# A change to a kernel

A Trainium2 kernel in raw Bass. Each change is traced through the code before it is run; then its result is given, and at the end why.

## The inputs

From the reference program:

~~~python
D_MODEL = 1024
BATCH = 1
SEQ = 1024
DEPTH = 1
D_LRU = 1024
LRU_HEADS = 16
LRU_BW = D_LRU // LRU_HEADS
RG_C = 8.0
CONV_K = 4
D_SSD = 1024
SSD_HEAD_DIM = 64
SSD_HEADS = D_SSD // SSD_HEAD_DIM
SSD_GROUPS = 4
SSD_STATE = 128
SSD_CHUNK = 128
SSD_CONV_DIM = D_SSD + 2 * SSD_GROUPS * SSD_STATE
D_MIX = D_LRU + D_SSD
IN_COLS = 2 * D_LRU + D_SSD + SSD_CONV_DIM + SSD_HEADS
MOE_GROUPS = 4
EXPERTS_PER_GROUP = 8
N_EXPERTS = MOE_GROUPS * EXPERTS_PER_GROUP
TOP_K = 2
D_EXPERT = 512
MOE_BLOCK = 128
EPS = 1e-6
kernel_name = "hybrid_rglru_ssd_hmoe_trunk"
~~~

The reference program's inputs, by name, type and shape:

~~~text
x: float32 [1, 1024, 1024]
norm_mix: float32 [1, 1024]
w_in: float32 [1, 1024, 5136]
lru_conv_w: float32 [1, 4, 1024]
lru_conv_b: float32 [1, 1024]
lru_wa: float32 [1, 16, 64, 64]
lru_ba: float32 [1, 16, 64]
lru_wx: float32 [1, 16, 64, 64]
lru_bx: float32 [1, 16, 64]
lru_lambda: float32 [1, 1024]
lru_norm: float32 [1, 1024]
ssd_conv_w: float32 [1, 4, 2048]
ssd_conv_b: float32 [1, 2048]
ssd_dt_bias: float32 [1, 16]
ssd_a_log: float32 [1, 16]
ssd_d: float32 [1, 16]
ssd_norm: float32 [1, 1024]
w_out: float32 [1, 2048, 1024]
norm_ffn: float32 [1, 1024]
w_coarse: float32 [1, 1024, 4]
b_coarse: float32 [1, 4]
w_fine: float32 [1, 4, 1024, 8]
b_fine: float32 [1, 4, 8]
w_gate: float32 [1, 32, 1024, 512]
w_up: float32 [1, 32, 1024, 512]
w_down: float32 [1, 32, 512, 1024]
final_norm: float32 [1024]
~~~

## The kernel

This version passes the check below. Parts that the changes do not touch are left out, as marked.

~~~python
from contextlib import ExitStack
import numpy as np
import concourse.bass as bass
from concourse import mybir
F32 = mybir.dt.float32
F32R = mybir.dt.float32r
I32 = mybir.dt.int32
ALU = mybir.AluOpType
ACT = mybir.ActivationFunctionType
AX_X = mybir.AxisListType.X
P = 128
D = 1024
SEQ = 1024
KT = D // P
TT = SEQ // P
NH = 16
HD = 64
NG = 4
CONV_K = 4
MG, EG = 4, 8
NE = MG * EG
DE = 512
EPS = 1e-6
DT_COL = 5 * D
GR = KT * P // 2
RAW, SPL = 5, 2
B_AT = 4
B_PER = 10
N_GR = B_AT + 8 * B_PER - 2
NR = MG + NE
MAX_OVER = 15
NBLK = NE + MAX_OVER + 1
CH = KT + DE // P
KD = DE // P
HL = 6
GU_AT, DN_AT = KT - CH, KT
DN_LAST = (NE - 1) * CH + KT
OVER_AT = NE * CH
PV_SIZES = dict(norm_mix=8, lru_cw=32, lru_cb=8, lru_ba=8, lru_bx=8, lam=8, lru_norm=8,
                ssd_norm=8, ssd_cw=64, ssd_cb=16, ssd_d=8)
PV = {}
for _n, _s in PV_SIZES.items():
    PV[_n] = sum(PV_SIZES[m] for m in list(PV_SIZES)[:list(PV_SIZES).index(_n)])
NPV = sum(PV_SIZES.values())
class Steps:
    def __init__(self, eng, sem):
        self.eng, self.sem, self.done, self.turn = eng, sem, 0, None
    def link(self, ins):
        ins.then_inc(self.sem, 1)
        self.done += 1
        self.eng.wait_ge(self.sem, self.done if self.turn is None else self.turn + self.done)
    def begin(self, i, per):
        self.turn, self.first, self.per = i * per, self.done, per
    def end(self, trips):
        assert self.done - self.first == self.per, (self.done - self.first, self.per)
        self.turn, self.done = None, self.first + trips * self.per
def link(eng, ins, sem, value):
    ins.then_inc(sem, 1)
    eng.wait_ge(sem, value)
def wait(eng, sem, value):
    if not (isinstance(value, int) and value <= 0):
        eng.wait_ge(sem, value)
def turns(eng, first, count, body, st=None, per=0):
    body(first)
    with eng.Fori(first + 1, first + count - 1) as i:
        if st:
            st.begin(i - (first + 1), per)
        body(i)
    if st:
        st.end(count - 2)
    body(first + count - 1)
def build(nc, a):
    with ExitStack() as ctx:
        def sb(name, shape, dt=F32):
            return ctx.enter_context(nc.sbuf_tensor(name, shape, dt))
        def sem(name):
            return ctx.enter_context(nc.semaphore(name))
        def dram(name, shape):
            return nc.dram_tensor(name, shape, F32).ap()
        acs_d, ea_d = dram("acs_d", [NH, SEQ]), dram("ea_d", [NH, SEQ])
        z_d = dram("z_d", [D, SEQ])
        h2_d, y_d = dram("h2_d", [SEQ, D]), dram("y_d", [2 * SEQ, D])
        ps = ctx.enter_context(nc.psum_tensor("ps", [P, 8, 512], F32))
        def pair(b):
            return ps[:, b:b + 2, :].rearrange("p b n -> p (b n)")
# ... lines 86 to 89 left out
        eps = sb("eps", [P, 2])
# ... lines 91 to 101 left out
        def hold(stack, name, shape, dt=F32):
            return stack.enter_context(nc.sbuf_tensor(name, shape, dt))
        XBC = hold(mixer, "XBC", [P, 16, SEQ])
        HR = hold(mixer, "HR", [P, KT, SEQ])
        def area_of(tile):
            def area(at, *dims):
                n = int(np.prod(dims))
                assert at + n <= tile.shape[1], (at, dims)
                t = tile[:, at:at + n]
                if len(dims) == 2:
                    return t.rearrange("p (a b) -> p a b", b=dims[1])
                if len(dims) == 3:
                    return t.rearrange("p (a b c) -> p a b c", b=dims[1], c=dims[2])
                return t
            return area
        first = ExitStack()
        XH = hold(first, "XH", [P, KT, SEQ], F32R)
        XL = hold(first, "XL", [P, KT, SEQ], F32R)
        tmp = hold(first, "tmp", [P, 8448])
        GH = hold(first, "GH", [P, SPL, GR], F32R)
        GL = hold(first, "GL", [P, SPL, GR], F32R)
        area = area_of(tmp)
        TR, AA, TI, A2, G = (area(1024 * k, D) for k in range(5))
# ... lines 125 to 130 left out
        HF = [HR[:, 2 + k, :].rearrange("p (k n) -> p k n", n=P) for k in range(2)]
        junk = HR[:, 4, :]
        NS = TT * NH
# ... lines 134 to 136 left out
        VR, ACS, EA = HR[0:NH, 6, :], HR[0:NH, 7, :], XBC[0:NH, 15, :]
# ... lines 138 to 140 left out
        YLH = hold(second, "YLH", [P, KT, SEQ], F32R)
        c_lo = hold(second, "c_lo", [P, 8448 + 2 * SPL * GR])
        area = area_of(c_hi)
        XDT, XW, SQL = area(0, D), area(1024, D), area(2048, D)
        BT, SM = area(3072, NG, P), area(3584, NG, P)
        EAB, STATE, YT, SQ = area(4096, KT, P), area(5120, D), area(6144, D), area(7168, D)
        area = area_of(c_lo)
        ZC = [area(1024 * k, KT, P) for k in range(2)]
        L = [area(2048, NH, P), area(8448, NH, P)]
        ACCL, ACCS = area(4096, D), area(5120, D)
        XC = area(6144, 12, P)
        XR = [area(at, 512) for at in (0, 512, 1024, 1536, 4096, 4608, 5120, 5632)]
        H2 = [area(0, D), area(1024, D)]
        H2T = area(4096, KT, P)
        JUNK = area(5120, D)
# ... lines 156 to 159 left out
        YSL = hold(third, "YSL", [P, KT, SEQ], F32R)
        hold(third, "over_x2", [P, KT, SEQ])
        YLL = hold(third, "YLL", [P, KT, SEQ], F32R)
        YSH = hold(third, "YSH", [P, KT, SEQ], F32R)
        LW = hold(third, "LW", [P, 2, KT, 512], F32R)
        hold(third, "over_h2", [P, 2048])
        SW = hold(third, "SW", [P, 2, 2, 512], F32R)
        third.close()
        iota, rowid1 = cst[:, 0:P], cst[:, P:P + 16]
        falling, above = cst[:, P + 16:P + 24], cst[:, P + 24:2 * P + 24]
        ring_dn = sb("ring_dn", [P, KD, D])
        split_b = sb("split_b", [P, 4, D], F32R)
        X2 = sb("X2", [P, TT, D])
        ring_gu = sb("ring_gu", [P, KT, D])
        XB, YB, SGH = sb("XB", [P, D]), sb("YB", [P, D]), sb("SGH", [P, 2 * DE])
        SG, HID = SGH[:, 0:DE], SGH[:, DE:2 * DE]
        XTH, XTL = sb("XTH", [P, D], F32R), sb("XTL", [P, D], F32R)
        HTH, HTL = sb("HTH", [P, DE], F32R), sb("HTL", [P, DE], F32R)
        split_a = sb("split_a", [P, 2, D], F32R)
        late = sb("late", [P, 8, D])
        split_c = sb("split_c", [P, 6, D], F32R)
        stay = sb("stay", [P, 8448 + 2 * SPL * GR - 6 * D])
        ring = [ring_gu[:, j, :] if j < KT else ring_dn[:, j - KT, :] for j in range(CH)]
        parts = [t[:, n, :] for t, m in ((split_a, 2), (split_b, 4), (split_c, 6))
                 for n in range(m)]
        WH, WL = parts[0::2], parts[1::2]
        wr = stay[:, 1536:1536 + KT * NR].rearrange("p (k n) -> p k n", n=NR)
        LG = stay[:, 1824:1824 + TT * NR].rearrange("p (t n) -> p t n", n=NR)
        nrow = stay[:, 2112:2112 + 2 * D + NR]
        const_in, late_in = sem("const_in"), sem("late_in")
        x_in = [sem(f"x_in{t}") for t in range(TT)]
        act_step, dve_step, pool_step = sem("act_step"), sem("dve_step"), sem("pool_step")
        par_done, ones_ready, hrow_in = map(sem, ("par_done", "ones_ready", "hrow_in"))
# ... lines 193 to 199 left out
        g_hi, g_lo, g_used = map(sem, ("g_hi", "g_lo", "g_used"))
        wblk_in, gt_mm, z_out = map(sem, ("wblk_in", "gt_mm", "z_out"))
        tap_u, tap_e, tap_o, u_ready, cv_e, cv_o = map(
            sem, ("tap_u", "tap_e", "tap_o", "u_ready", "cv_e", "cv_o"))
        gate_act, a2_act, m2_ready, sq_act, lru_done, silu_e, silu_o, g_act, lru_g, z_act = map(
            sem, ("gate_act", "a2_act", "m2_ready", "sq_act", "lru_done", "silu_e", "silu_o",
                  "g_act", "lru_g", "z_act"))
        xc_in, ea_in = sem("xc_in"), sem("ea_in")
# ... lines 208 to 224 left out
        ht2_mm, ht2_act, lg_mm, lg_done = map(sem, ("ht2_mm", "ht2_act", "lg_mm", "lg_done"))
        rt = late[:, :, :].rearrange("p a n -> p (a n)")
        at = [0]
        def route_tile(*dims):
            n = int(np.prod(dims))
            t = rt[:, at[0]:at[0] + n]
            at[0] += n
            if len(dims) == 2:
                return t.rearrange("p (a b) -> p a b", b=dims[1])
            if len(dims) == 3:
                return t.rearrange("p (a b c) -> p a b c", b=dims[1], c=dims[2])
            return t
# ... lines 237 to 239 left out
        r_o = [route_tile(TT, EG) for _ in range(2)]
        r_cmax, r_pm, r_gw, r_w1, r_m1, r_m2 = (route_tile(TT) for _ in range(6))
        r_exp = route_tile(TT * (MG + 1))
        r_M = [route_tile(TT, NE) for _ in range(2)]
        r_sum, r_pre, r_tmp = (route_tile(TT, NE) for _ in range(3))
        r_tot, r_cnt, r_nov, r_oinc, r_ost = (route_tile(NE) for _ in range(5))
        r_rk, r_J, r_slot, r_os, r_eid, r_blk, r_g = (route_tile(2 * TT) for _ in range(7))
        r_A = route_tile(2 * TT, P)
        r_B = route_tile(2 * TT, NBLK)
        r_ge = route_tile(16, NE)
        rt_arg, rt_exp, rk_in, rk_mm, ab_in, tab_mm, tab_ready = map(
            sem, ("rt_arg", "rt_exp", "rk_in", "rk_mm", "ab_in", "tab_mm", "tab_ready"))
        wch_in = [sem(f"wch_in{j}") for j in range(CH)]
        hi_made, lo_made, ch_used, xb_in, xb_mm, xt_hi, xt_lo, sg_act, hid_ready = map(
            sem, ("hi_made", "lo_made", "ch_used", "xb_in", "xb_mm", "xt_hi", "xt_lo", "sg_act",
                  "hid_ready"))
        hidt_mm, ht_hi, ht_lo, yb_act, y_out = map(
            sem, ("hidt_mm", "ht_hi", "ht_lo", "yb_act", "y_out"))
        YL = [late[:, 2 * p:2 * p + 2, :] for p in range(2)]
        FSQ = late[:, 6, :]
        yl_in = [sem("yl_in0"), sem("yl_in1")]
        x3_ready, dev3, o_ready, out_done = map(sem, ("x3_ready", "dev3", "o_ready", "out_done"))
        block = ctx.enter_context(nc.Block())
        def param(name, i, k=0):
            return pv[:, bass.ds(i + (PV[name] + k), 1)]
        @block.sync
        def _(sp):
            for t in range(TT):
                sp.dma_start(xall[:, t, :], a["x"][t]).then_inc(x_in[t], 16)
                if t == 1:
                    sp.dma_start(pv[:, :], a["pv"]).then_inc(const_in, 16)
                    sp.dma_start(ident[:, :], a["ident"]).then_inc(const_in, 16)
                    sp.dma_start(tri[:, :], a["tri"]).then_inc(const_in, 16)
            def granule(at, slot):
                sp.dma_start(raw[:, slot % RAW, :], a["win"][bass.ds(at, 1)].rearrange(
                    "a p n -> p (a n)")).then_inc(g_in[slot % RAW], 16)
            def blocks(i):
                sp.dma_start(wblk, a["wblk"][bass.ds(i, 1)].rearrange(
                    "a p g n -> p (a g) n")).then_inc(wblk_in, 16)
# ... lines 279 to 297 left out
            def chunk_loads(c, p):
                wait(sp, ts_mm, c)
                sp.dma_start(XC, XBC[:, 0:12, bass.ds(c * P, P)]).then_inc(xc_in, 16)
                if isinstance(c, int) and c == 0:
                    sp.wait_ge(lru_done, 8)
                elif isinstance(c, int) and c == 1:
                    sp.wait_ge(g_used, N_GR)
                wait(sp, y_mm, c - 1)
                sp.dma_start(L[p], acs_d[:, bass.ds(c * P, P)].partition_broadcast(P)
                             ).then_inc(l_in[p], 16)
            def two_chunks(i):
                for p in range(2):
                    chunk_loads(i * 2 + p, p)
# ... lines 311 to 313 left out
            def w_granule(n):
                sp.dma_start(wraw[:, n % 3, :], a["wout"][n]).then_inc(w_in3[n % 3], 16)
            def x_half(m):
                sp.dma_start(XR[m % 8], a["x"][m % 8][:, m // 8 * 512:(m // 8 + 1) * 512]
                             ).then_inc(x_in[m % 8], 16)
            sp.wait_ge(ts_mm, 8)
            for n in range(3):
# ... lines 321 to 345 left out
            def load(j, e):
                sp.dma_start(ring[j], a["moe"][bass.ds(e * CH + j, 1)].rearrange(
                    "a p n -> p (a n)")).then_inc(wch_in[j], 16)
# ... lines 349 to 353 left out
                    sp.wait_ge(lo_made, e * CH + (GU_AT - CH + j + 1))
                    load(j, e)
                for j in range(KT, CH):
                    sp.wait_ge(lo_made, e * CH + (DN_AT - 2 * CH + j + 1))
                    load(j, e - 1)
            for j in range(KT, CH):
                sp.wait_ge(lo_made, (NE - 1) * CH + DN_AT - CH + j + 1)
                sp.dma_start(ring[j], a["moe"][(NE - 1) * CH + j]).then_inc(wch_in[j], 16)
            sp.wait_ge(tab_ready, 1)
            n_over = sp.value_load(over_i[0:1, 15:16], min_val=0, max_val=MAX_OVER)
            with sp.Fori(0, MAX_OVER) as o:
                with sp.If(n_over > o):
                    e = sp.value_load(over_i[0:1, bass.ds(o, 1)], min_val=0, max_val=NE - 1)
                    for j in range(CH):
                        sp.wait_ge(lo_made, o * CH + (OVER_AT - CH + 1 + j))
                        load(j, e)
            sp.wait_ge(y_out, n_over * 16 + NE * 16)
            for t in range(TT):
                if t >= 2:
                    sp.wait_ge(x3_ready, t - 1)
                sp.dma_start(YL[t % 2], y_d.rearrange("(k t p) d -> t p k d", p=P, k=2)[t]
                             ).then_inc(yl_in[t % 2], 16)
            sp.wait_ge(out_done, 16 * TT)
        @block.tensor
        def _(pe):
            def project(at, slot, bank):
                for q in range(2):
                    pe.wait_ge(g_lo, at + (q + 1))
                    w = (slot + q) % SPL
                    for k in range(KT // 2):
                        col = slice(k * P, (k + 1) * P)
                        kk = q * (KT // 2) + k
                        for n, (wp, x) in enumerate(((GH, XH), (GH, XL), (GL, XH))):
                            for h in range(2):
                                mm = pe.matmul(ps[:, bank + h, :], wp[:, w, col],
                                               x[:, kk, h * 512:(h + 1) * 512],
                                               start=(kk == 0 and n == 0),
                                               stop=(kk == KT - 1 and n == 2))
                    mm.then_inc(g_used, 1)
            pe.wait_ge(const_in, 48)
# ... lines 394 to 419 left out
            def turn(i):
# ... lines 421 to 439 left out
                if not (isinstance(i, int) and i == 7):
                    pe.wait_ge(cv_o, i + 1)
                    project(at + 8, 0, 2)
            turns(pe, 0, 8, turn)
            pe.wait_ge(g_act, 8)
            pe.wait_ge(cv_o, 8)
            pe.wait_ge(gate_act, 16)
            pe.wait_ge(silu_o, 8)
            def chunk(c):
# ... lines 449 to 457 left out
                for g in range(NG):
                    mm = pe.matmul(ps[:, 5, g * P:(g + 1) * P], XC[:, KT + g, :],
                                   XBC[:, 12 + g, bass.ds(c * P, P)], start=True, stop=True)
                mm.then_inc(ts_mm, 1)
                pe.wait_ge(xw_ready, c + 1)
# ... lines 463 to 470 left out
                for j in range(KT):
                    mm = pe.matmul(ps[:, 4 + j // 4, (j % 4) * P:(j % 4 + 1) * P],
                                   STATE[:, j * P:(j + 1) * P],
                                   XBC[:, 12 + j // 2, bass.ds(c * P, P)],
                                   start=True, stop=True)
                mm.then_inc(yo_mm, 1)
# ... lines 477 to 484 left out
            LP = [None]
            def two_chunks(i):
                for p in range(2):
                    LP[0] = L[p]
                    chunk(i * 2 + p)
# ... lines 490 to 496 left out
            def product(n, t, bank, parts, w):
                cols = slice(t * P, (t + 1) * P)
                k = n % KT
                for m, (y, wp) in enumerate(((parts[0], w[0]), (parts[0], w[1]),
                                             (parts[1], w[0]))):
                    mm = pe.matmul(ps[:, bank, :], y[:, k, cols], wp,
                                   start=(k == 0 and m == 0), stop=(k == KT - 1 and m == 2))
                return mm
# ... lines 505 to 532 left out
            def last_half(t, half):
                for k in range(half * KT // 2, (half + 1) * KT // 2):
                    if t == 0:
                        pe.wait_ge(w_lo, 3 * KT + k + 1)
                    mm = product(3 * KT + k, t, t % 2, (YSH, YSL),
                                 [LW[:, q, k, :] for q in range(2)])
                if half == 1:
                    mm.then_inc(last_mm, 1)
            def turn_h2(t):
                pe.wait_ge(h2_ready, t + 1)
                if t >= 1:
                    pe.wait_ge(ht2_act, t)
                for k in range(KT):
                    mm = pe.transpose(ps[:, 4 + k // 4, (k % 4) * P:(k % 4 + 1) * P],
                                      H2[t % 2][:, k * P:(k + 1) * P], ident[:, :])
                mm.then_inc(ht2_mm, 1)
            def route(t):
                pe.wait_ge(ht2_act, t + 1)
                if t >= 1:
                    pe.wait_ge(lg_done, t)
                for k in range(KT):
                    mm = pe.matmul(ps[:, 6, 0:NR], H2T[:, k, :], wr[:, k, :],
                                   start=(k == 0), stop=(k == KT - 1))
                mm.then_inc(lg_mm, 1)
# ... lines 557 to 582 left out
            def turn_rows(count):
                pe.wait_ge(xb_in, count * 16)
                for k in range(KT):
                    mm = pe.transpose(ps[:, 2 + k // 4, (k % 4) * P:(k % 4 + 1) * P],
                                      XB[:, k * P:(k + 1) * P], ident[:, :])
                mm.then_inc(xb_mm, 1)
            def split_product(bank, hi, lo, k, at, slot, last):
                pe.wait_ge(lo_made, at + 1)
                rows = slice(k * P, (k + 1) * P)
                for n, (x, w) in enumerate(((hi, WH), (hi, WL), (lo, WH))):
                    for h in range(2):
                        mm = pe.matmul(ps[:, bank + h, :], x[:, rows],
                                       w[slot % HL][:, h * 512:(h + 1) * 512],
                                       start=(k == 0 and n == 0), stop=(last and n == 2))
                mm.then_inc(ch_used, 1)
            def gate_up(b, at, slot):
                pe.wait_ge(xt_lo, b + 1)
                pe.wait_ge(hid_ready, b)
                for k in range(KT):
                    split_product(0, XTH, XTL, k, at + k, slot + k, k == KT - 1)
            def down(b, at, slot):
                pe.wait_ge(ht_lo, b + 1)
                pe.wait_ge(yb_act, b)
                for k in range(KD):
                    split_product(5, HTH, HTL, k, at + k, slot + k, k == KD - 1)
            def turn_hidden(b):
                pe.wait_ge(hid_ready, b + 1)
                for k in range(KD):
                    mm = pe.transpose(ps[:, 4, k * P:(k + 1) * P], HID[:, k * P:(k + 1) * P],
                                      ident[:, :])
                mm.then_inc(hidt_mm, 1)
# ... lines 614 to 631 left out
        def _(act):
            st = Steps(act, act_step)
            act.wait_ge(par_done, 1)
            for t in range(TT):
                act.wait_ge(x_in[t], 16)
                st.link(act.activation(junk, xall[:, t, :], ACT.Square,
                                       accum_out=stat[:, 0, t:t + 1]))
            link(act, act.activation(stat[:, 1, 0:TT], stat[:, 0, 0:TT], ACT.Sqrt,
                                     bias=eps[:, 0:1], scale=1.0 / D), dev_ready, 1)
            act.wait_ge(inv_ready, 1)
            def upper(t):
                act.wait_ge(hf_ready, 2 * t + 2)
                act.activation(XH[:, :, t * P:(t + 1) * P], HF[t % 2], ACT.Copy
                               ).then_inc(xh_ready, 1)
# ... lines 646 to 670 left out
            def z_tile(i):
                link(act, act.activation(A2, pair(2), ACT.Silu), z_act, i + 1)
                act.dma_start(z_d.rearrange("(j p) n -> j p n", p=P)[bass.ds(i, 1)].rearrange(
                    "a p n -> p (a n)"), A2).then_inc(z_out, 16)
            act.wait_ge(g_used, 4)
            z_tile(0)
            act.wait_ge(scr_out, 32)
            act.wait_ge(dt_ready, 1)
            def turn(i):
                used = i * B_PER + B_AT
                two = lambda q: XBC[:, :, :].rearrange("p (i q) n -> p i q n", q=2)[
                    :, bass.ds(i, 1), q, :].rearrange("p a n -> p (a n)")
                xbc = lambda q: XBC[:, bass.ds(i * 2 + q, 1), :].rearrange("p a n -> p (a n)")
                act.wait_ge(g_used, used + 2)
                link(act, act.activation(HR[:, bass.ds(i, 1), :].rearrange("p a n -> p (a n)"), pair(4), ACT.Identity, bias=param("lru_cb", i),
                                         scale=param("lru_cw", i, 24)), tap_u, i + 1)
                act.wait_ge(g_used, used + 4)
                link(act, act.activation(xbc(0), pair(0), ACT.Identity,
                                         bias=param("ssd_cb", i * 2),
                                         scale=param("ssd_cw", i * 2, 48)), tap_e, i + 1)
                act.wait_ge(cv_e, i + 1)
                link(act, act.activation(two(0), two(0), ACT.Silu), silu_e, i + 1)
                act.wait_ge(gt_mm, i * 2 + 1)
                link(act, act.activation(TR, pair(6), ACT.Tanh,
                                         bias=prep[:, 0, bass.ds(i, 1)], scale=0.5),
                     gate_act, i * 2 + 1)
                act.wait_ge(gt_mm, i * 2 + 2)
                link(act, act.activation(TI, pair(4), ACT.Tanh,
                                         bias=prep[:, 1, bass.ds(i, 1)], scale=0.5),
                     gate_act, i * 2 + 2)
                st.link(act.activation(AA, TR, ACT.Exp, bias=prep[:, 2, bass.ds(i, 1)],
                                       scale=prep[:, 2, bass.ds(i, 1)]))
                st.link(act.activation(TR, TR, ACT.Tanh, bias=prep[:, 3, bass.ds(i, 1)],
                                       scale=prep[:, 3, bass.ds(i, 1)]))
                act.wait_ge(z_out, i * 16 + 16)
                link(act, act.activation(A2, AA, ACT.Square), a2_act, i + 1)
                act.wait_ge(m2_ready, i + 1)
                link(act, act.activation(A2, A2, ACT.Sqrt, bias=eps[:, 1:2]), sq_act, i + 1)
                act.wait_ge(g_used, used + 6)
                link(act, act.activation(xbc(1), pair(2), ACT.Identity,
                                         bias=param("ssd_cb", i * 2, 1),
                                         scale=param("ssd_cw", i * 2, 49)), tap_o, i + 1)
                act.wait_ge(cv_o, i + 1)
                link(act, act.activation(two(1), two(1), ACT.Silu), silu_o, i + 1)
                act.wait_ge(g_used, used + 8)
                wait(act, lru_g, i)
                link(act, act.activation(G, pair(0), ACT.Gelu_apprx_tanh), g_act, i + 1)
                if not (isinstance(i, int) and i == 7):
                    act.wait_ge(g_used, used + 10)
                    z_tile(i + 1)
            turns(act, 0, 8, turn, st, 2)
            act.wait_ge(g_used, N_GR)
            act.wait_ge(lru_g, 8)
            def decay_exp(c, p):
                act.wait_ge(diff_ready, c + 1)
                link(act, act.activation(L[p], L[p], ACT.Relu, scale=-1.0), clamped, c + 1)
                link(act, act.activation(L[p], L[p], ACT.Exp, scale=-1.0), e_ready, c + 1)
            def chunk(c, p, last=False):
                act.wait_ge(ts_mm, c + 1)
                wait(act, st_mm, c)
                link(act, act.activation(BT.rearrange("p g n -> p (g n)"), ps[:, 4, :],
                                         ACT.Copy), bt_ready, c + 1)
                wait(act, accl, c)
                y = HR[:, bass.ds(c, 1), :].rearrange("p a n -> p (a n)")
                link(act, act.activation(SQL, y, ACT.Square), sql, c + 1)
                link(act, act.activation(y, y, ACT.Copy, scale=param("lru_norm", c)),
                     lru_w, c + 1)
                act.activation(YLH[:, bass.ds(c, 1), :].rearrange("p a n -> p (a n)"), y,
# ... lines 739 to 744 left out
                link(act, act.activation(SQ.rearrange("p (k n) -> p k n", n=P),
                                         XBC[:, 0:KT, bass.ds(c * P, P)], ACT.Square),
                     sqs, c + 1)
            def decay_loads(c, p):
                wait(act, yt_done, c)
                for q in range(2):
                    act.dma_start(EAB[HD * q:HD * (q + 1)], ea_d.rearrange(
                        "(j q) s -> q j s", q=2)[q][:, bass.ds(c * P, P)
                        ].partition_broadcast(HD)).then_inc(ea_in, 16)
                wait(act, comb, c - 1)
                act.dma_start(ZC[p], z_d.rearrange("(j p) n -> p j n", p=P)[
                    :, :, bass.ds(c * P, P)]).then_inc(zc_in[p], 16)
# ... lines 757 to 765 left out
            act.wait_ge(ss_mm, 1)
            link(act, act.activation(stat[:, 3, :], ps[:, 7, 0:2 * TT], ACT.Sqrt,
                                     bias=eps[:, 0:1], scale=1.0 / D), devo, 1)
            act.wait_ge(ssd_w, 8)
            act.wait_ge(comb, 8)
            for k in range(KT):
                act.activation(YSH[:, k, :], XBC[:, k, :], ACT.Copy).then_inc(ysh_act, 1)
            for t in range(TT):
                act.wait_ge(x2_done, t + 1)
                if t >= 1:
                    act.wait_ge(h2_ready, t)
                st.link(act.activation(JUNK, X2[:, t, :], ACT.Square,
                                       accum_out=stat[:, 0, t:t + 1]))
                link(act, act.activation(stat[:, 1, t:t + 1], stat[:, 0, t:t + 1], ACT.Sqrt,
                                         bias=eps[:, 0:1], scale=1.0 / D), dev2, t + 1)
                act.wait_ge(ht2_mm, t + 1)
                if t >= 1:
# ... lines 783 to 787 left out
            def to_hi(j, b, at, slot):
                act.wait_ge(wch_in[j], b * 16 + 16)
                if not (isinstance(at, int) and at < HL):
                    act.wait_ge(ch_used, at + (1 - HL))
                act.activation(WH[slot % HL], ring[j], ACT.Copy).then_inc(hi_made, 1)
            def gates(b, used):
                act.wait_ge(ch_used, used)
                if not (isinstance(b, int) and b == 0):
                    act.wait_ge(hid_ready, b)
                act.activation(SG, ps[:, 0, :], ACT.Silu).then_inc(sg_act, 1)
            def rows_hi(b):
                act.wait_ge(xb_mm, b + 1)
                act.activation(XTH[:, :], pair(2), ACT.Copy).then_inc(xt_hi, 1)
            def hidden_hi(b):
                act.wait_ge(hidt_mm, b + 1)
                act.activation(HTH[:, :], ps[:, 4, :], ACT.Copy).then_inc(ht_hi, 1)
            def rows_out(b, used):
                act.wait_ge(ch_used, used)
                act.wait_ge(y_out, b * 16)
                act.activation(YB[:, :], pair(5), ACT.Copy).then_inc(yb_act, 1)
# ... lines 808 to 820 left out
            def turn(b, last):
                for j in range(KT // 2, KT):
                    to_hi(j, b, b * CH + (GU_AT + j), GU_AT + j)
                for j in range(KT, CH):
                    to_hi(j, b - 1, b * CH + (DN_AT - CH + j), DN_AT - CH + j)
                gates(b, b * CH + (GU_AT + KT))
                rows_hi(b + 1)
                if not last:
                    for j in range(KT // 2):
                        to_hi(j, b + 1, b * CH + (CH + GU_AT + j), GU_AT + j)
                hidden_hi(b)
                rows_out(b - 1, b * CH + DN_AT)
# ... lines 833 to 849 left out
            for t in range(TT):
                act.wait_ge(x3_ready, t + 1)
                st.link(act.activation(FSQ, X2[:, t, :], ACT.Square,
                                       accum_out=stat[:, 4, t:t + 1]))
                if t % 4 == 3:
                    half = slice(t - 3, t + 1)
                    link(act, act.activation(stat[:, 5, half], stat[:, 4, half], ACT.Sqrt,
                                             bias=eps[:, 0:1], scale=1.0 / D), dev3, t // 4 + 1)
            for t in range(TT):
                act.wait_ge(o_ready, t + 1)
                act.dma_start(a["out"][t], X2[:, t, :]).then_inc(out_done, 16)
        @block.vector
        def _(dve):
            st = Steps(dve, dve_step)
            st.link(dve.memset(eps[:, 0:1], EPS))
            dve.memset(eps[:, 1:2], 1e-30).then_inc(par_done, 1)
            link(dve, dve.memset(ones[:, :], 1.0), ones_ready, 1)
            dve.wait_ge(dev_ready, 1)
            link(dve, dve.reciprocal(stat[:, 2, 0:TT], stat[:, 1, 0:TT]), inv_ready, 1)
            dve.wait_ge(const_in, 48)
            def lower(t):
                dve.wait_ge(xh_ready, t + 1)
                cols = slice(t * P, (t + 1) * P)
                dve.tensor_tensor(XL[:, :, cols], HF[t % 2], XH[:, :, cols].bitcast(F32),
                                  ALU.subtract).then_inc(xl_ready, 1)
# ... lines 875 to 887 left out
            def softplus_tail(v, e, s, s2, p, out):
                st.link(dve.tensor_scalar(s, e, 2.0, None, ALU.add))
                st.link(dve.reciprocal(s, s))
                st.link(dve.tensor_tensor(s, s, e, ALU.mult))
                st.link(dve.tensor_tensor(s2, s, s, ALU.mult))
                st.link(dve.tensor_scalar(p, s2, 1.0 / 15, None, ALU.mult))
                for n in (13, 11, 9, 7, 5, 3):
                    st.link(dve.scalar_tensor_tensor(p, p, 1.0 / n, s2, ALU.add, ALU.mult))
                st.link(dve.scalar_tensor_tensor(p, p, 1.0, s, ALU.add, ALU.mult))
                st.link(dve.tensor_scalar(p, p, 2.0, None, ALU.mult))
                st.link(dve.scalar_tensor_tensor(out, v, 0.0, p, ALU.max, ALU.add))
# ... lines 899 to 926 left out
            link(dve, dve.tensor_tensor(colv[:, 2, :, :], colv[:, 2, :, :], th(dt), ALU.mult),
                 dt_ready, 1)
            def taps(acc, bank, name, i, stride, last_sem, count, col=0):
                for back in (1, 2, 3):
                    w = param(name, i, stride * (3 - back) + col)
                    ins = dve.scalar_tensor_tensor(
                        acc(back), pair(bank)[:, 0:SEQ - back], w, acc(back),
                        ALU.mult, ALU.add)
                    if back < 3:
                        st.link(ins)
                    else:
                        link(dve, ins, last_sem, count)
            def turn(i):
                part = lambda t, j: lambda n: t[:, bass.ds(j, 1), n:].rearrange(
                    "p a n -> p (a n)")
                hr = part(HR, i)
                dve.wait_ge(tap_u, i + 1)
                taps(hr, 4, "lru_cw", i, 8, u_ready, i + 1)
                dve.wait_ge(tap_e, i + 1)
                taps(part(XBC, i * 2), 0, "ssd_cw", i * 2, 16, cv_e, i + 1)
                dve.wait_ge(a2_act, i + 1)
                link(dve, dve.scalar_tensor_tensor(A2, A2, 1.0, TR, ALU.add, ALU.mult),
                     m2_ready, i + 1)
                st.link(dve.scalar_tensor_tensor(TI, TI, 1.0, hr(0), ALU.add, ALU.mult))
                dve.wait_ge(sq_act, i + 1)
                st.link(dve.scalar_tensor_tensor(TI, TI, 0.5, A2, ALU.mult, ALU.mult))
                link(dve, dve.tensor_tensor_scan(hr(0), AA, TI, 0.0, ALU.mult, ALU.add),
                     lru_done, i + 1)
                dve.wait_ge(tap_o, i + 1)
                taps(part(XBC, i * 2 + 1), 2, "ssd_cw", i * 2, 16, cv_o, i + 1, 1)
                dve.wait_ge(g_act, i + 1)
                link(dve, dve.tensor_tensor(hr(0), hr(0), G, ALU.mult), lru_g, i + 1)
            turns(dve, 0, 8, turn, st, 8)
            dve.wait_ge(g_used, N_GR)
            st.link(dve.memset(STATE, 0.0))
            s3 = lambda t, n=P: t.rearrange("p (a n) -> p a n", n=n)
            def squares(c):
                dve.wait_ge(sqs, c + 1)
                dve.tensor_reduce(ACCS[:, bass.ds(c * P, P)],
                                  SQ.rearrange("p (k n) -> p n k", n=P), AX_X, ALU.add
                                  ).then_inc(accs, 1)
            def chunk(c, p, turn):
                col = lambda q: colv[:, q, bass.ds(c, 1), :].rearrange(
                    "p a h -> p (a h)").unsqueeze(2).to_broadcast([P, NH, HD])
                dve.wait_ge(xp_mm, c + 1)
                wait(dve, y_mm, c)
                wait(dve, st_mm, c)
                link(dve, dve.tensor_tensor(s3(XW, HD), s3(pair(0), HD), col(2), ALU.mult),
# ... lines 975 to 1000 left out
                dve.wait_ge(xd_ready, c + 1)
                y = XBC[:, 0:KT, bass.ds(c * P, P)]
                st.link(dve.tensor_tensor(s3(YT), s3(YT), y, ALU.add))
                dve.wait_ge(zc_in[p], turn * 16 + 16)
# ... lines 1005 to 1015 left out
            def logits(t):
                dve.wait_ge(lg_mm, t + 1)
                link(dve, dve.tensor_tensor(LG[:, t, :], ps[:, 6, 0:NR], nrow[:, 2 * D:],
                                            ALU.add), lg_done, t + 1)
# ... lines 1020 to 1022 left out
            for k in range(KT):
                dve.wait_ge(ysh_act, k + 1)
                dve.tensor_tensor(YSL[:, k, :], XBC[:, k, :], YSH[:, k, :].bitcast(F32),
                                  ALU.subtract).then_inc(ysl_done, 1)
            for m in range(3 * TT):
                t, cols = m % TT, slice(0, 512) if m // TT != 1 else slice(512, D)
                x2 = X2[:, t, cols]
                dve.wait_ge(pass_mm, m + 1)
                if m < 2 * TT:
                    dve.wait_ge(x_in[t], 16 * (m // TT + 2))
                    ins = dve.scalar_tensor_tensor(x2, ps[:, t, :], stat[:, 4, t:t + 1], XR[t],
                                                   ALU.mult, ALU.add)
                else:
                    dve.wait_ge(evac, m)
                    ins = dve.scalar_tensor_tensor(
                        x2, ps[:, t, :], stat[:, 4, TT + t:TT + t + 1], x2, ALU.mult, ALU.add)
                ins.then_inc(evac, 1)
            for t in range(TT):
                x2 = X2[:, t, 512:D]
                dve.wait_ge(last_mm, t + 1)
                link(dve, dve.scalar_tensor_tensor(x2, ps[:, t % 2, :],
# ... lines 1044 to 1047 left out
                if t >= 2:
                    dve.wait_ge(h2_out[t % 2], 16 * (t // 2))
                    dve.wait_ge(ht2_mm, t - 1)
                link(dve, dve.scalar_tensor_tensor(H2[t % 2], X2[:, t, :], stat[:, 2, t:t + 1],
                                                   nrow[:, 0:D], ALU.mult, ALU.mult),
                     h2_ready, t + 1)
# ... lines 1054 to 1058 left out
            def first_max(vals, w, mx, eq, pos, out):
                st.link(dve.tensor_reduce(mx, vals, AX_X, ALU.max))
                st.link(dve.tensor_tensor(eq, vals, b3(mx, w), ALU.is_equal))
                st.link(dve.tensor_tensor(pos, eq, falling[:, 0:w].unsqueeze(1)
                                          .to_broadcast([P, TT, w]), ALU.mult))
                st.link(dve.tensor_reduce(r_pm, pos, AX_X, ALU.max))
                st.link(dve.tensor_tensor(out, pos, b3(r_pm, w), ALU.is_equal))
# ... lines 1066 to 1089 left out
            def per_choice(table, out):
                for k in range(2):
                    st.link(dve.tensor_tensor(r_tmp, r_M[k], table, ALU.mult))
                    st.link(dve.tensor_reduce(out[:, k * TT:(k + 1) * TT], r_tmp, AX_X, ALU.add))
            def multiples(vals, op, out):
                st.link(dve.tensor_scalar(out, vals, float(P), None, op))
                for m in range(2, TT):
                    st.link(dve.scalar_tensor_tensor(out, vals, float(P * m), out, op, ALU.add))
# ... lines 1098 to 1139 left out
            def normed_rows(half):
                at = slice(4 * half, 4 * half + 4)
                dve.wait_ge(dev3, half + 1)
                st.link(dve.reciprocal(stat[:, 6, at], stat[:, 5, at]))
                for t in range(4 * half, 4 * half + 4):
                    dve.scalar_tensor_tensor(X2[:, t, :], X2[:, t, :], stat[:, 6, t:t + 1],
                                             nrow[:, D:2 * D], ALU.mult, ALU.mult
                                             ).then_inc(o_ready, 1)
            def to_lo(j, at, slot):
                dve.wait_ge(hi_made, at + 1)
                dve.tensor_tensor(WL[slot % HL], ring[j], WH[slot % HL].bitcast(F32),
                                  ALU.subtract).then_inc(lo_made, 1)
            def hidden(b):
                dve.wait_ge(sg_act, b + 1)
                dve.tensor_tensor(HID, SG, ps[:, 1, :], ALU.mult).then_inc(hid_ready, 1)
            def rows_lo(b):
                dve.wait_ge(xt_hi, b + 1)
                dve.tensor_tensor(XTL[:, :], pair(2), XTH[:, :].bitcast(F32),
                                  ALU.subtract).then_inc(xt_lo, 1)
            def hidden_lo(b):
                dve.wait_ge(ht_hi, b + 1)
                dve.tensor_tensor(HTL[:, :], ps[:, 4, :], HTH[:, :].bitcast(F32),
                                  ALU.subtract).then_inc(ht_lo, 1)
# ... lines 1163 to 1171 left out
            def turn(b, last):
                for j in range(KT // 2, KT):
                    to_lo(j, b * CH + (GU_AT + j), GU_AT + j)
                for j in range(KT, CH):
                    to_lo(j, b * CH + (DN_AT - CH + j), DN_AT - CH + j)
                hidden(b)
                rows_lo(b + 1)
                if not last:
                    for j in range(KT // 2):
                        to_lo(j, b * CH + (CH + GU_AT + j), GU_AT + j)
                hidden_lo(b)
            with dve.Fori(1, NE - 1) as b:
                turn(b, False)
            turn(NE - 1, True)
            for j in range(KT, CH):
                to_lo(j, DN_LAST - KT + j, DN_LAST - KT + j)
            n_over = dve.value_load(over_i[0:1, 15:16], min_val=0, max_val=MAX_OVER)
            with dve.Fori(0, MAX_OVER) as o:
                with dve.If(n_over > o):
                    for j in range(KT):
                        to_lo(j, o * CH + (OVER_AT + j), j)
                    hidden(o + NE)
                    rows_lo(o + (NE + 1))
                    for j in range(KT, CH):
                        to_lo(j, o * CH + (OVER_AT + j), j)
                    hidden_lo(o + NE)
            for t in range(TT):
                dve.wait_ge(yl_in[t % 2], 16 * (t // 2 + 1))
                for k in range(2):
                    ins = dve.scalar_tensor_tensor(X2[:, t, :], YL[t % 2][:, k, :],
                                                   wts[:, k, t:t + 1], X2[:, t, :],
                                                   ALU.mult, ALU.add)
                    if k == 0:
                        st.link(ins)
                    else:
                        ins.then_inc(x3_ready, 1)
                if t == 5:
                    normed_rows(0)
            normed_rows(1)
        @block.gpsimd
        def _(pool):
            st = Steps(pool, pool_step)
            def split(at, slot, loads):
                r, w = slot % RAW, slot % SPL
                pool.wait_ge(g_in[r], loads * 16)
                wait(pool, g_used, at + (1 - SPL))
                link(pool, pool.tensor_tensor(GH[:, w, :], raw[:, r, :],
                                        ones[:, 0:1].to_broadcast([P, GR]), ALU.mult),
                     g_hi, at + 1)
                pool.tensor_tensor(GL[:, w, :], raw[:, r, :], GH[:, w, :].bitcast(F32),
                                   ALU.subtract).then_inc(g_lo, 1)
# ... lines 1223 to 1225 left out
            def turn(i, count=B_PER):
                for g in range(count):
                    split(i * B_PER + (B_AT + g), B_AT + g,
                          i * (B_PER // RAW) + ((B_AT + g) // RAW + 1))
# ... lines 1230 to 1234 left out
            def decays(c, p, turn):
                pool.wait_ge(l_in[p], turn * 16 + 16)
                link(pool, pool.tensor_tensor(
                    L[p], L[p], colv[:, 0, bass.ds(c, 1), :].rearrange("p a h -> p (a h)")
                    .unsqueeze(2).to_broadcast([P, NH, P]), ALU.subtract), diff_ready, c + 1)
            chunk_y = lambda c: XBC[:, 0:KT, bass.ds(c * P, P)]
            def chunk(c, p, turn, last=False):
                pool.wait_ge(xc_in, c * 16 + 16)
# ... lines 1243 to 1248 left out
                pool.wait_ge(ylh_act, c + 1)
                part = lambda t: t[:, bass.ds(c, 1), :].rearrange("p a n -> p (a n)")
                pool.tensor_tensor(part(YLL), part(HR), part(YLH).bitcast(F32),
                                   ALU.subtract).then_inc(yll_done, 1)
                if last:
# ... lines 1254 to 1259 left out
            def split_w(n):
                k, q, last = n % KT, n // KT, n >= 3 * KT
                hi, lo = ((LW[:, q2, k, :] if last else SW[:, n % 2, q2, :]) for q2 in range(2))
                pool.wait_ge(w_in3[n % 3], 16 * (n // 3 + 1))
                if n < 2:
                    pool.wait_ge(y_mm, 7)
                elif not last:
                    if (n - 2) % KT == KT - 1:
                        pool.wait_ge(pass_mm, n - 1)
                    else:
                        pool.wait_ge(w_used, (n - 2) // KT * (KT - 1) + (n - 2) % KT + 1)
                else:
                    pool.wait_ge(pass_mm, 2 * TT)
                raw_w = wraw[:, n % 3, :]
# ... lines 1274 to 1298 left out
            def gather(b):
                if not (isinstance(b, int) and b == 0):
                    pool.wait_ge(xb_mm, b)
                st.link(pool.tensor_copy(idx_g[:, :], tab_i[:, 1, bass.ds(b, 1)]))
                pool.tensor_tensor(pad[:, 0:1], one, one, ALU.mult)
                pool.indirect_dma_start(
                    out=XB[:, :], out_offset=None, in_=h2_d,
                    in_offset=bass.IndirectOffsetOnAxis(ap=idx_g[:, 0:1], axis=0),
                    bounds_check=SEQ - 1, oob_is_err=False).then_inc(xb_in, 16)
            def scatter(b):
                pool.wait_ge(yb_act, b + 1)
                pool.wait_ge(y_out, b * 16)
                st.link(pool.tensor_copy(idx_s[:, :], tab_i[:, 0, bass.ds(b, 1)]))
                pool.tensor_tensor(pad[:, 1:2], one, one, ALU.mult)
                pool.indirect_dma_start(
                    out=y_d, out_offset=bass.IndirectOffsetOnAxis(ap=idx_s[:, 0:1], axis=0),
                    in_=YB[:, :], in_offset=None, bounds_check=2 * SEQ - 1,
                    oob_is_err=False).then_inc(y_out, 16)
# ... lines 1317 to 1333 left out
def kernel(**inputs):
# ... lines 1335 to 1380 left out
    for name, v in arrays.items():
        feeds["in_" + name] = np.ascontiguousarray(v)
        a[name] = nc.dram_tensor("in_" + name, v.shape, F32, kind="ExternalInput").ap()
    a["out"] = nc.dram_tensor("out_x", (TT, P, D), F32, kind="ExternalOutput").ap()
# ... lines 1385 to 1388 left out
~~~

## The check

Each version is built for the chip and then run in the instruction-level simulator with its race detector on. The run must end, and the outputs must be finite and agree with the reference within bounds. A version can fail by a data race, a semaphore race, a deadlock, NaN or inf, wrong values, a read of memory that it has not written, or a refusal by the build. The simulator fills memory that was never written with NaN and refuses most reads of bytes that still belong to an earlier tile.

## Change 1, to the kernel above

~~~diff
--- before.py
+++ after.py
@@ -255,9 +255,11 @@
                   "hid_ready"))
         hidt_mm, ht_hi, ht_lo, yb_act, y_out = map(
             sem, ("hidt_mm", "ht_hi", "ht_lo", "yb_act", "y_out"))
-        YL = [late[:, 2 * p:2 * p + 2, :] for p in range(2)]
+        YL = [(late if t < 3 else ring_gu)[:, 2 * (t % 3):2 * (t % 3) + 2, :] for t in range(TT - 2)]
+        YL += [ring_dn[:, 0:2, :], ring_dn[:, 2:4, :]]
         FSQ = late[:, 6, :]
-        yl_in = [sem("yl_in0"), sem("yl_in1")]
+        yl_in = [x_in[t] for t in range(TT)]
+        yl_before = [3] * TT
         x3_ready, dev3, o_ready, out_done = map(sem, ("x3_ready", "dev3", "o_ready", "out_done"))
         block = ctx.enter_context(nc.Block())
         def param(name, i, k=0):
@@ -369,10 +371,8 @@
                         load(j, e)
             sp.wait_ge(y_out, n_over * 16 + NE * 16)
             for t in range(TT):
-                if t >= 2:
-                    sp.wait_ge(x3_ready, t - 1)
-                sp.dma_start(YL[t % 2], y_d.rearrange("(k t p) d -> t p k d", p=P, k=2)[t]
-                             ).then_inc(yl_in[t % 2], 16)
+                sp.dma_start(YL[t], y_d.rearrange("(k t p) d -> t p k d", p=P, k=2)[t]
+                             ).then_inc(yl_in[t], 16)
             sp.wait_ge(out_done, 16 * TT)
         @block.tensor
         def _(pe):
@@ -704,12 +704,12 @@
                                        scale=prep[:, 3, bass.ds(i, 1)]))
                 act.wait_ge(z_out, i * 16 + 16)
                 link(act, act.activation(A2, AA, ACT.Square), a2_act, i + 1)
-                act.wait_ge(m2_ready, i + 1)
-                link(act, act.activation(A2, A2, ACT.Sqrt, bias=eps[:, 1:2]), sq_act, i + 1)
                 act.wait_ge(g_used, used + 6)
                 link(act, act.activation(xbc(1), pair(2), ACT.Identity,
                                          bias=param("ssd_cb", i * 2, 1),
                                          scale=param("ssd_cw", i * 2, 49)), tap_o, i + 1)
+                act.wait_ge(m2_ready, i + 1)
+                link(act, act.activation(A2, A2, ACT.Sqrt, bias=eps[:, 1:2]), sq_act, i + 1)
                 act.wait_ge(cv_o, i + 1)
                 link(act, act.activation(two(1), two(1), ACT.Silu), silu_o, i + 1)
                 act.wait_ge(g_used, used + 8)
@@ -948,12 +948,12 @@
                 link(dve, dve.scalar_tensor_tensor(A2, A2, 1.0, TR, ALU.add, ALU.mult),
                      m2_ready, i + 1)
                 st.link(dve.scalar_tensor_tensor(TI, TI, 1.0, hr(0), ALU.add, ALU.mult))
+                dve.wait_ge(tap_o, i + 1)
+                taps(part(XBC, i * 2 + 1), 2, "ssd_cw", i * 2, 16, cv_o, i + 1, 1)
                 dve.wait_ge(sq_act, i + 1)
                 st.link(dve.scalar_tensor_tensor(TI, TI, 0.5, A2, ALU.mult, ALU.mult))
                 link(dve, dve.tensor_tensor_scan(hr(0), AA, TI, 0.0, ALU.mult, ALU.add),
                      lru_done, i + 1)
-                dve.wait_ge(tap_o, i + 1)
-                taps(part(XBC, i * 2 + 1), 2, "ssd_cw", i * 2, 16, cv_o, i + 1, 1)
                 dve.wait_ge(g_act, i + 1)
                 link(dve, dve.tensor_tensor(hr(0), hr(0), G, ALU.mult), lru_g, i + 1)
             turns(dve, 0, 8, turn, st, 8)
@@ -1196,9 +1196,9 @@
                         to_lo(j, o * CH + (OVER_AT + j), j)
                     hidden_lo(o + NE)
             for t in range(TT):
-                dve.wait_ge(yl_in[t % 2], 16 * (t // 2 + 1))
+                dve.wait_ge(yl_in[t], 16 * (yl_before[t] + 1))
                 for k in range(2):
-                    ins = dve.scalar_tensor_tensor(X2[:, t, :], YL[t % 2][:, k, :],
+                    ins = dve.scalar_tensor_tensor(X2[:, t, :], YL[t][:, k, :],
                                                    wts[:, k, t:t + 1], X2[:, t, :],
                                                    ALU.mult, ALU.add)
                     if k == 0:
~~~

### Trace

1. The diff, hunk by hunk.
 - Setup: `YL` becomes eight [P, 2, D] views over `late`, `ring_gu` and `ring_dn`; `yl_in` becomes the `x_in` semaphores; `yl_before` is 3 for each.
 - SP tail: the `x3_ready` wait goes; loads go to `YL[t]` and signal `yl_in[t]`.
 - ACT turn: the odd tap `xbc(1)` (PSUM banks 2, 3, `tap_o`) moves ahead of the `m2_ready` wait and the Sqrt on `A2` (`sq_act`).
 - DVE turn: the odd taps (`cv_o`) move ahead of the `sq_act` wait, the `TI*A2` product and the scan (`lru_done`).
 - DVE tail: waits and reads use `yl_in[t]` and `YL[t]`.

2. Views. t = 0, 1, 2 give `late` rows 0:2, 2:4, 4:6; t = 3, 4, 5 give `ring_gu` rows 0:2, 2:4, 4:6; t = 6, 7 give `ring_dn` 0:2 and 2:4. `ring_gu` has KT = 8 rows and `ring_dn` KD = 4, so all are in bounds and disjoint. `FSQ` is `late` row 6, apart from them. No storage is added, and dropping the `x3_ready` wait is harmless because no view is used twice.

3. Semaphore values. Does 16 * (3 + 1) = 64 match? `x_in[t]` gets 16 from the `x` load, then 16 from each `x_half(m)`. DVE waits for 16 * (m // TT + 2), which is 32 for m = 0..7 and 48 for m = 8..15. The earlier total is therefore 48, seen by DVE before X2 is formed, and the YL load brings it to 64. The Trainium skill's DMA page warns of two in-flight DMAs sharing one semaphore; here the former increments were consumed at 48 long before SP issues YL. This count closes.

4. Are the rings free when YL lands? SP waits `y_out` for `n_over * 16 + NE * 16`. The last scatter waits `yb_act`, `rows_out` waits `ch_used`, and `split_product` waits `lo_made` at + 1 for the last chunk. `to_lo` is the last reader of a ring slot and itself waits `hi_made`, so both readers are done. Overflow loads run only under `n_over > o` and are consumed under the same condition on DVE. The rings are free.

5. `late` rows 4:6 are columns 4096..6143. By the printed sizes, `r_A` begins near column 1768 plus the omitted tiles, so `r_B` or `r_ge` lies there. These are routing scratch; the table products are finished at `tab_ready`, which SP has waited for. `wts` and `tab_i` are separate names whose allocation is left out. Nothing printed reads those columns later.

6. Step counts. DVE turn: two linked steps in each of three `taps` calls plus two on `TI` make 8, matching `per` = 8. ACT keeps 2. Moving the calls leaves the counts intact.

7. Deadlock question for the reorder. DVE signals `m2_ready` before waiting `tap_o`; ACT signals `tap_o` before waiting `m2_ready`, needing only `g_used` used + 6. DVE signals `cv_o` before waiting `sq_act`; ACT signals `sq_act` before waiting `cv_o`. No cycle appears there. The PE lines feeding used + 6 are left out in part.

8. PSUM. ACT reads `pair(2)` and its `link` finishes before DVE taps read the same banks. During the Sqrt, ACT works in SBUF on `A2`. PE's visible next write to bank 2, `project(at + 8, 0, 2)`, waits `cv_o` i + 1, hence after the taps. No bank conflict arises.

9. What did `cv_o` carry before? Formerly DVE completed the `TI*A2` product (`st.link`) and the scan (`link ... lru_done`) before the odd taps, so `cv_o` = i + 1 implied that `A2`, `AA` and `TI` had been read. Now `cv_o` precedes these reads. Who relied on this implication?

10. `TR`, `AA`, `TI` in trip i + 1. ACT writes `TR` after `gt_mm` 2(i + 1) + 1. The gate products need the conv output `u_ready` of trip i + 1, which DVE gives only after finishing trip i; the PE wait itself is in the omitted lines. Also `act.wait_ge(cv_e, i + 1)` in that trip precedes the gate activations: DVE signals that `cv_e` after trip i's linked scan. These three are ordered by a printed line.

11. `A2`. At the end of ACT's turn i, `z_tile(i + 1)` runs `act.activation(A2, pair(2), ACT.Silu)`. That is within turn i, before the `cv_e` wait of trip i + 1. DVE's read in turn i is `scalar_tensor_tensor(TI, TI, 0.5, A2, ...)`. Which wait orders that read before the write? Take i = 0. ACT after Sqrt: `sq_act` = 1, waits `cv_o` 1, Silu, `g_used` 4 + 8 = 12, `wait(act, lru_g, 0)`, which is skipped, Gelu, `g_used` 14, then writes `A2`. `cv_o` 1 now comes before the product. `g_used` 14 comes from PE, whose printed gate is `cv_o` 1 as well, plus `g_lo` from Pool, whose `split` waits only `g_in` and `g_used`. Nothing returns from the product.

12. Middle trip, i = 3: `wait(act, lru_g, 3)` is met by trip 2's final multiply, so it covers trip 2's product and not trip 3's. The write of `A2` by `z_tile(4)` again has only `cv_o` 4 and `g_used` behind it. Trip 7 skips `z_tile`, so trips 0 to 6 are exposed. `lru_done` is waited for in print only by SP, at 8.

13. Could the order be implied by the engines? The Trainium skill states that engines run in parallel and synchronize only through semaphores. DVE may be before the product while ACT proceeds on `cv_o`. In time the product would probably run well before `z_tile`, since PE must first finish granules, so values may come out right; but no edge exists. A hidden PE wait on `lru_done` among the omitted `turn` lines would supply one; no printed line does.

14. Second phase. SP still waits `lru_done` 8 before `L[0]`, ACT waits `lru_g` 8, and DVE's steps in the turn are each linked, so later reuse holds.

15. Weighing: the tail with eight YL buffers holds and no deadlock appears. The one fault is the lost order between DVE's read of `A2` and ACT's `z_tile(i + 1)` write, present from the first trip. The race detector is expected to report it as two unordered accesses to SBUF, ahead of any wrong value.

Verdict before the run: it fails with a data race (chance of passing: 10 in 100).

### Result

The version failed with a data race.

~~~text
RaceCondition: Single-core race (core 0)
WRITE(tmp) without proper synchronization with prior op READ(tmp) which is DVE instruction #66, but this WRITE is only synchronized with DVE instructions through #65.
Prior Instruction I-4496 : DVE TensorScalarPtr wait:S[sq_act]>=1 out=[dt.float32@tmp_set+2048:[[8448, 128], [1, 1024]]] in=[dt.float32@tmp_set+2048:[[8448, 128], [1, 1024]], 0.5, dt.float32@tmp_set+3072:[[8448, 128], [1, 1024]]] op0=AluOpType.mult reverse0=False op1=AluOpType.mult reverse1=False apply_transpose=False is_tensor_scalar_addr=False is_scalar_tensor_tensor=True is_tensor_tensor_scan=False negate_second_output=False  update:S[dve_step]++1
Current Instruction I-3507 : ACT Activation wait:S[g_used]>=14 out=[dt.float32@tmp_set+3072:[[8448, 128], [1, 1024]]] in=[dt.float32@ps_set+1024:[[4096, 128], [1, 1024]], 0, 1, 0] func=ActivationFunctionType.Silu  update:S[z_act]++1
~~~

## Trying a fix

Step 11 found it: DVE #66, I-4496 after `sq_act` 1, reads `A2` (`tmp` + 3072); ACT I-3507, after `g_used` 14, overwrites it knowing DVE only through #65. The moved taps emptied `cv_o` of that order; `lru_done`, i + 1, follows the read and restores it.

~~~diff
--- before.py
+++ after.py
@@ -718,4 +718,5 @@
                 if not (isinstance(i, int) and i == 7):
                     act.wait_ge(g_used, used + 10)
+                    act.wait_ge(lru_done, i + 1)
                     z_tile(i + 1)
             turns(act, 0, 8, turn, st, 2)
~~~

DVE signals `lru_done` i + 1 after the linked product and the scan, so every `z_tile(i + 1)` write follows that trip's read of `A2`. DVE needs only signals ACT has already given, `sq_act` and `tap_o` among them, so no cycle is visible and no step count changes. The remaining risk is a second fault in the left-out lines or in the YL tail, which the first message stopped short of; the printed orders there close, so passing is likely. Chance of passing: 88 in 100.

The patched version passed the check.

The run confirms the added wait: the message is gone and the check passes (the patched version was not run on a chip). It is a cure. `lru_done` also waits for the scan, which does not read `A2`, so `z_tile(i + 1)` follows that scan, as it did through `cv_o` before the change; the odd taps stay early. By the printed lines the same wait would also serve ahead of the Gelu (not run). The YL hunks and the reorder were not tested alone.

## Why change 1 failed

The rule is the Trainium skill's architecture page: engines run in parallel and only semaphores order them. Before the change, DVE's program order protected these lines: the linked product came ahead of the odd `taps`, so their last signal implied that `A2` had been read. A chip has no other protection, so an early Silu would corrupt `TI` (not run on a chip).

The trace in hindsight. Step 11 decided it, on the reasoning of step 9, and named the pair and the first trip that the message then showed. Two asides are too narrow, without effect on the verdict: DVE's own `link` on the scan also waits for `lru_done` (step 12), and Pool's `split` also waits for its own `g_hi` through `link` (step 11). The column sum 1768 in step 5, the 64 in step 3 and the 8 linked steps in step 6 all recount. Step 13 left open an unseen PE wait on `lru_done`; the message settles that no such order exists. Steps 5, 7 and 10 leaned in part on left-out lines; the patched version's pass supports the eight `YL` views and the absence of a deadlock in the simulator. No second fault showed.

To carry over. When a reorder on one engine moves a signalling block ahead of other work, list what that semaphore used to imply about the reads and writes that it now precedes. For each later conflicting access on another engine, find a semaphore order, direct or through other engines, that still covers them.
